# A change to a kernel

A Trainium2 kernel in Tile for eight cores. Each change is traced through the code before it is run; then its result is given, and at the end why.

## The inputs

From the reference program:

~~~python
D_MODEL = 1024
BATCH = 1
SEQ = 512
DEPTH = 1
GLA_HEADS = 4
GLA_DK = D_MODEL // 8
GLA_DV = D_MODEL // 4
GLA_GATE_RANK = 16
GLA_TAU = 16.0
GLA_CHUNK = 64
GLA_K_WIDTH = GLA_HEADS * GLA_DK
GLA_V_WIDTH = GLA_HEADS * GLA_DV
ATT_GROUPS = ((128, 1), (512, 4), (2048, 16))
ATT_HEADS_PER_GROUP = 8
ATT_HEAD_DIM = 64
ATT_BLOCK = 128
ROT_DIM = ATT_HEAD_DIM // 4
ROPE_THETA = 500000.0
ATT_QKV_WIDTH = len(ATT_GROUPS) * ATT_HEADS_PER_GROUP * ATT_HEAD_DIM
ATT_OUT_WIDTH = ATT_HEADS_PER_GROUP * ATT_HEAD_DIM
IN_SPLIT_SIZES = (GLA_K_WIDTH, GLA_K_WIDTH, GLA_V_WIDTH, GLA_V_WIDTH, GLA_GATE_RANK,
                  ATT_QKV_WIDTH, ATT_QKV_WIDTH, ATT_QKV_WIDTH, D_MODEL, D_MODEL)
IN_WIDTH = sum(IN_SPLIT_SIZES)
N_EXPERTS = 32
TOP_K = 4
EXPERT_FF = D_MODEL
SWIGLU_LIMIT = 7.0
SWIGLU_ALPHA = 1.702
MOE_BLOCK = 128
EPS = 1e-5
kernel_name = 'hybrid_gla_dilated_attn_moe'
_drawn_inputs = setup_float32
def setup_float32(seed: int = 0) -> dict:
    key = jax.random.key(0)
    ks = jax.random.split(key, 17)
    def nrm(k, shape, scale):
        return jax.random.normal(k, shape, jnp.float32) * scale
    return {
        'x': nrm(ks[0], (BATCH, SEQ, D_MODEL), 1.0),
        'norm_mix_g': 1.0 + nrm(ks[1], (DEPTH, D_MODEL), 0.02),
        'w_in': nrm(ks[2], (DEPTH, D_MODEL, IN_WIDTH), D_MODEL ** -0.5),
        'gla_gate_up': nrm(ks[3], (DEPTH, GLA_GATE_RANK, GLA_K_WIDTH), GLA_GATE_RANK ** -0.5),
        'gla_gate_bias': nrm(ks[4], (DEPTH, GLA_K_WIDTH), 0.1),
        'gla_norm_g': 1.0 + nrm(ks[5], (DEPTH, GLA_DV), 0.02),
        'w_branch_gla': nrm(ks[6], (DEPTH, GLA_V_WIDTH, D_MODEL), GLA_V_WIDTH ** -0.5),
        'w_branch_att': nrm(ks[7], (DEPTH, ATT_OUT_WIDTH, D_MODEL), ATT_OUT_WIDTH ** -0.5),
        'w_mix_out': nrm(ks[8], (DEPTH, D_MODEL, D_MODEL), D_MODEL ** -0.5),
        'norm_ffn_g': 1.0 + nrm(ks[9], (DEPTH, D_MODEL), 0.02),
        'router_w': nrm(ks[10], (DEPTH, D_MODEL, N_EXPERTS), D_MODEL ** -0.5),
        'router_b': nrm(ks[11], (DEPTH, N_EXPERTS), 0.01),
        'expert_w_gate_up': nrm(ks[12], (DEPTH, N_EXPERTS, D_MODEL, 2 * EXPERT_FF), D_MODEL ** -0.5),
        'expert_b_gate_up': nrm(ks[13], (DEPTH, N_EXPERTS, 2 * EXPERT_FF), 0.01),
        'expert_w_down': nrm(ks[14], (DEPTH, N_EXPERTS, EXPERT_FF, D_MODEL), EXPERT_FF ** -0.5),
        'expert_b_down': nrm(ks[15], (DEPTH, N_EXPERTS, D_MODEL), 0.01),
        'norm_final_g': 1.0 + nrm(ks[16], (D_MODEL,), 0.02),
    }
def setup_float32(seed=0):
    import zlib
    import numpy as np
    out = dict(_drawn_inputs(seed))
    spreads = {}
    factors = {'expert_b_gate_up': 8.0, 'expert_b_down': 8.0, 'norm_final_g': 2.859}
    for name, (base, spread) in spreads.items():
        noise = np.random.default_rng([zlib.crc32(name.encode()), seed]).standard_normal(out[name].shape)
        drawn = base * np.exp(spread * noise) if base else spread * noise
        out[name] = jnp.asarray(drawn.astype(out[name].dtype))
    for name, factor in factors.items():
        out[name] = (out[name] * factor).astype(out[name].dtype)
    return out
def setup_inputs():
    return {k: jnp.asarray(v).astype(jnp.bfloat16) for k, v in setup_float32(0).items()}
~~~

## The kernel

This version passes the check below. Parts that the changes do not touch are left out, as marked.

~~~python
import numpy as np
import ml_dtypes
from concourse import mybir
import concourse.bass as bass
BF = mybir.dt.bfloat16
F32 = mybir.dt.float32
FH = mybir.dt.float16
A = mybir.AluOpType
AF = mybir.ActivationFunctionType
RG = [list(range(8))]
EPS = 1e-5
CAP = 96
ALLC = ("core_a", "core_b", "hbm")
def input_shard_spec():
    return {
        "gla_gate_up": (None, None, ("core_a", "core_b")),
        "gla_gate_bias": (None, ("core_a", "core_b")),
        "gla_norm_g": (None, "hbm"),
        "w_branch_gla": (None, None, ALLC),
        "w_branch_att": (None, None, ALLC),
        "w_mix_out": (None, ALLC, None),
        "expert_w_gate_up": (None, ALLC, None, None),
        "expert_b_gate_up": (None, ALLC, None),
        "expert_w_down": (None, ALLC, None, None),
    }
def _tables():
    bf = ml_dtypes.bfloat16
    ident = np.eye(128, dtype=np.float32)
    ii = np.arange(128)
    NEG = -1e30
    q, k = ii[:, None], ii[None, :]
    g0 = np.concatenate([np.where(k >= q, 0.0, NEG), np.where(k <= q, 0.0, NEG)], 1)
    def dil(d):
        off = np.where((q - k) % d == 0, 0.0, NEG)
        dg = np.where(((q - k) % d == 0) & (k <= q), 0.0, NEG)
        return np.concatenate([off, off, off, dg], 1)
    masks = np.concatenate([g0, dil(4), dil(16)], 1)
    j, i = ii[:, None], ii[None, :]
    glam = ((j // 64 == i // 64) & (j <= i)).astype(np.float32)
    ustrict = (j < i).astype(np.float32)
    rot = np.zeros((128, 128), np.float32)
    for h in range(2):
        for m in range(8):
            rot[h * 64 + m + 8, h * 64 + m] = 1
            rot[h * 64 + m, h * 64 + m + 8] = 1
    cb = np.concatenate([rot, glam, ustrict, masks], 1).astype(bf)
    ident = ident.astype(bf)
    inv = 500000.0 ** (-np.arange(8, dtype=np.float32) * (2.0 / 16))
    ang = (np.arange(512, dtype=np.float32)[:, None] * inv[None, :]).astype(np.float32)
    c, s = np.cos(ang).T, np.sin(ang).T
    C = np.ones((64, 512), np.float32)
    S = np.zeros((64, 512), np.float32)
# ... lines 53 to 56 left out
    ct = np.tile(C, (2, 1)).astype(np.float16)
    st = np.tile(S, (2, 1)).astype(np.float32)
    return ident, cb, ct, st
def kernel(tc, ins, outs):
# ... lines 61 to 64 left out
    cb_d = nc.inline_tensor(cb_np, name="cb_tab")
# ... lines 66 to 70 left out
    w_in = ins["w_in"]
    def dma(o, i):
        return nc.sync.dma_start(out=o, in_=i)
    def tt(o, a, b, op, eng=None):
        return (eng or nc.vector).tensor_tensor(out=o, in0=a, in1=b, op=op)
    def ts(o, i, s1, op0, s2=None, op1=None, eng=None):
        kw = {} if op1 is None else dict(op1=op1)
        return (eng or nc.vector).tensor_scalar(out=o, in0=i, scalar1=s1, scalar2=s2, op0=op0, **kw)
    def stt(o, a, s, b, op0, op1, **kw):
        return nc.vector.scalar_tensor_tensor(out=o, in0=a, scalar=s, in1=b, op0=op0, op1=op1, **kw)
    def act(o, i, f, **kw):
        return nc.scalar.activation(out=o, in_=i, func=f, **kw)
    def mm(o, l, r, st, sp, **kw):
        return nc.tensor.matmul(o, lhsT=l, rhs=r, start=st, stop=sp, **kw)
    def exch(out_, in_, **kw):
        with tc.collective(replica_groups=RG, shared_outs=[out_], sems=1) as cc:
            (s,) = cc.sems
            inc = cc.remote_dma_broadcast_einops(out_, in_, remote_sem=s, **kw)
            return cc.wait_inc(s, inc, acquire=[out_]).ins
    import contextlib
    es = contextlib.ExitStack()
    with es:
        cst = es.enter_context(tc.sbuf_pool(name="cst", bufs=1))
# ... lines 94 to 98 left out
        def ps(shape=(128, 512), dt=F32):
            return pool[0].tile(list(shape), dt, tag="ps", name="ps")
        def bank(tag, bufs, esz):
            n = 2048 if tag == "t2" else {"b8": 8192, "b4": 4096, "t1": 1024}[tag]
            def f(shape, dt, name):
                return cst.tile(shape, dt, tag=tag, bufs=bufs, name=name)
            return f
        b8 = bank("b8", 2, 0)
        b4 = bank("b4", 4, 0)
        t2 = bank("t2", 5, 0)
        t1 = bank("t1", 3, 0)
        ones = cst.tile([128, 128], BF, name="ones")
        nc.vector.memset(ones[:], 1.0)
        xT = pe.tile([128, 8, 512], FH, name="xT")
        rmask = pe.tile([128, 512], BF, name="rmask")
        nc.vector.memset(rmask[:], 1.0)
        nc.vector.memset(rmask[:].rearrange("p (c i) -> p c i", i=64)[:, :, 0:1], 0.0)
        def warm(rhs, n):
            p = ps()
            for i in range(n):
                mm(p[:, 0:rhs.shape[-1]], ones[:], rhs, True, True)
        ident = cst.tile([128, 128], BF, name="ident")
        dma(ident[:], id_d[:])
        x_sb = pe.tile([128, 4, 1024], BF, name="x_sb", offset=0)
        for b in range(4):
            dma(x_sb[:, b, :], ins["x"][0, b * 128:(b + 1) * 128, :])
        vr = pe.tile([26, 128], BF, name="vr")
# ... lines 126 to 131 left out
        c64 = pid * 64
        def wload(dst, off, n):
            dma(dst, w_in[0, :, bass.ds(off, n)].rearrange("(k p) n -> p k n", p=128))
        R1 = 16384
        wV = pe.tile([128, 8, 464], BF, name="wV", offset=R1)
        wA = [pe.tile([128, 8, 128], BF, name="wA%d" % i, offset=R1 + 7424 + 2048 * i) for i in range(8)]
# ... lines 138 to 147 left out
        cb = cst.tile([128, 128], BF, name="ustr")
        rg = pe.tile([128, 256], BF, name="rg")
        dma(rg[:], cb_d[:, 0:256])
        rot, glam = rg[:, 0:128], rg[:, 128:256]
        ct = pe.tile([128, 512], FH, name="ct", offset=R2 + 2048)
        dma(ct[:], ct_d[:])
        st = pe.tile([128, 512], F32, name="st", offset=R2)
# ... lines 155 to 157 left out
        gup = pe.tile([16, 128], BF, name="gup")
# ... lines 159 to 161 left out
        masks = pe.tile([128, 1280], BF, name="masks")
# ... lines 163 to 167 left out
        xo = pe.tile([64, 1024], BF, name="xo")
# ... lines 169 to 177 left out
        rw_b = cst.tile([128, 8, 32], BF, name="rw_b")
        dma(rw_b[:], ins["router_w"][0].rearrange("(k p) n -> p k n", p=128))
        rb_b = cst.tile([64, 32], BF, name="rb_b")
        dma(rb_b[:], ins["router_b"][0:1, :].broadcast_to([64, 32]))
        bdn = cst.tile([32, 1024], BF, name="bdn")
        dma(bdn[:], ins["expert_b_down"][0])
        br = pe.tile([32, 256], BF, name="br")
        dma(br[:], ins["expert_b_gate_up"][0].rearrange("e (t n) -> (e t) n", n=256))
        def wsrc(e, i):
            return ins["expert_w_gate_up"][0, e, :, i * 1024:(i + 1) * 1024] if i < 2 else ins["expert_w_down"][0, e]
        def wtile(pool_, e, i, gate=None):
            t = pool_.tile([128, 8, 1024], BF, tag="w", name="w")
            src = wsrc(e, i)
            for q in range(4):
                if gate is not None:
                    with tc.issue_after(gate):
                        nc.gpsimd.tensor_copy(t[0:1, 2 * q, 0:1], ident[0:1, 0:1])
                dma(t[:, 2 * q:2 * q + 2], src[q * 256:(q + 1) * 256].rearrange("(k p) n -> p k n", p=128))
            return t
        wt = {}
# ... lines 198 to 200 left out
        identh = cst.tile([128, 128], FH, name="identh")
        mh1 = cst.tile([128, 1], F32, name="mh1")
        nc.vector.memset(mh1[:], -0.5)
        epst = cst.tile([128, 1], F32, name="epst")
        nc.vector.memset(epst[:], EPS)
        nc.scalar.preload_act_table_set("natural_log_exp_and_others")
        ssq = cst.tile([128, 4], F32, name="ssq")
        rss, xss, pts = [], [None] * 4, [None] * 4
        def x_sq(b):
            junk = pe.tile([128, 1024], BF, name="junk%d" % b, offset=12288 + 2048 * (b % 2))
            if b == 0:
                stt(junk[:], x_sb[:, b, :], 1.0, x_sb[:, b, :], A.mult, A.mult, accum_out=ssq[:, b:b + 1])
            else:
                act(junk[:], x_sb[:, b, :], AF.Square, accum_out=ssq[:, b:b + 1])
        def x_ts(b):
            rs = cst.tile([128, 1], F32, name="rs", bufs=4)
            ts(rs[:], ssq[:, b:b + 1], 1.0 / 1024, A.mult, EPS, A.add)
            nc.gpsimd.tensor_tensor(out=rs[:], in0=rs[:], in1=mh1[:], op=A.pow)
            rss.append(rs)
        def x_xs(b):
            xs = pe.tile([128, 1024], FH, name="xs%d" % b, offset=8192 + 2048 * (b % 2))
            ts(xs[:], x_sb[:, b, :], rss[b][:, 0:1], A.mult)
            p = ps(shape=(128, 1024), dt=FH)
            for k in range(8):
                nc.tensor.transpose(p[:, k * 128:(k + 1) * 128], xs[:, k * 128:(k + 1) * 128], identh[:])
            pts[b] = p
        def x_ev(b):
            pv = pts[b][:].rearrange("p (k j) -> p k j", k=8)
            tt(xT[:, 0:5, b * 128:(b + 1) * 128], pv[:, 0:5, :], gmix[:, 0:5].unsqueeze(2).broadcast_to([128, 5, 128]), A.mult)
            for k in range(5, 8):
                act(xT[:, k, b * 128:(b + 1) * 128], pv[:, k, :], AF.Copy, scale=gmix[:, k:k + 1])
        ET = mybir.EngineType
        with tc.manual_schedule(engines={ET.PE, ET.DVE, ET.Activation}):
# ... lines 234 to 239 left out
            vec = cst.tile([128, 26], F32, name="vec")
# ... lines 241 to 258 left out
        def proj(t):
            p = ps()
            for k in range(8):
                mm(p[:], wA[t][:, k, :], xT[:, k, :], k == 0, k == 7)
            return p
        roped = [None] * 3
        lows = [None] * 3
        def rope_tile(t):
            p = proj(t)
            raw = pe.tile([128, 512], FH, name="raw%d" % t, offset=R2 + 3072 + 1024 * (t % 2))
# ... lines 269 to 271 left out
            o = pe.tile([128, 512], FH, name="ro%d" % t)
            ta = pe.tile([128, 512], FH, name="ta")
# ... lines 274 to 276 left out
            lo = pe.tile([64, 512], FH, name="lo%d" % t)
# ... lines 278 to 280 left out
        avt = pe.tile([128, 4, 192], FH, name="avt")
        gvt = pe.tile([128, 4, 256], FH, name="gvt")
        glt = pe.tile([128, 4, 16], FH, name="glt")
# ... lines 284 to 293 left out
        glrT = pe.tile([16, 512], FH, name="glrT", offset=12288)
# ... lines 295 to 297 left out
        s32 = lambda name, i: pe.tile([128, 512], F32, name=name, offset=2048 * i)
# ... lines 299 to 305 left out
        lnb = cst.tile([128, 1], F32, name="lnb")
        nc.vector.memset(lnb[:], float(np.log(128.0 ** -0.5)))
        dec = pe.tile([128, 8], F32, name="dec")
# ... lines 309 to 315 left out
        qe = pe.tile([128, 512], BF, name="qe")
        ke = pe.tile([128, 512], BF, name="ke")
        kd = pe.tile([128, 512], BF, name="kd")
        ysa = t1([64, 512], FH, "ysa")
        oh = []
        def gla_k():
            p = proj(4)
            tt(ke[:], p[:], e2[:], A.mult)
            tt(kd[:].rearrange("p (c i) -> p c i", i=64), ke[:].rearrange("p (c i) -> p c i", i=64),
               dec[:].unsqueeze(2).broadcast_to([128, 8, 64]), A.mult)
            p = proj(3)
            tt(qe[:], p[:], e1[:], A.mult)
        def gla_state():
# ... lines 329 to 331 left out
            kdt = pe.tile([128, 4, 128], BF, name="kdt")
# ... lines 333 to 337 left out
            at = pe.tile([128, 512], BF, name="at")
# ... lines 339 to 342 left out
            stb = pe.tile([128, 7, 256], BF, name="stb", offset=12288)
            for n in range(7):
# ... lines 345 to 349 left out
                stf = pe.tile([128, 256], F32, name="stf", bufs=2)
# ... lines 351 to 365 left out
        def sigm(o, z, tmp):
            ts(tmp, z, -80.0, A.max)
            act(tmp, tmp, AF.Exp, scale=-1.0)
            act(tmp, tmp, AF.Ln, bias=1.0)
            act(o, tmp, AF.Exp, scale=-1.0)
        s32b = lambda name: pe.tile([128, 512], F32, name=name, offset={"gz": R1 + 7424 + 6144, "gs": R1 + 7424 + 8192, "rsd": R2, "gt": R2 + 3072}[name])
        gs, gz = s32b("gs"), s32b("gz")
        def gla_gr():
            p = proj(5)
            ts(gz[:], p[:], gng, A.mult)
            sigm(gs[:], p[:], gs[:])
            tt(gz[:], gz[:], gs[:], A.mult)
        def gla_out():
            ssp = ps()
            for half in (1, 0):
                sq = pe.tile([128, 512], BF, name="sq%d" % half, offset=R1 + 5120 + 1024 * half)
# ... lines 382 to 387 left out
            ysg = pe.tile([128, 512], FH, name="ysg")
# ... lines 389 to 392 left out
        def att(qb):
# ... lines 394 to 397 left out
            mx = pe.tile([128, 8], F32, name="mx", bufs=2)
            pr = pe.tile([128, 1280], FH, name="pr%d" % qb, offset=R1 + 2560 * (qb % 2))
            done = []
            base = 0
            for pi, gs_ in enumerate(parts):
                sc = pool[0].tile([128, 1024], F32, tag="sc", bufs=2, name="sc")
# ... lines 404 to 430 left out
            prT = pe.tile([128, 10, 128], FH, name="prT%d" % qb, offset=R1 + 7424 + 2560 * (qb % 2))
# ... lines 432 to 446 left out
        def gates():
            for t in (6, 7):
                p = proj(t)
                z = cst.tile([128, 512], FH, name="sg%d" % t)
                zt = s32b("gt")
                sigm(z[:], p[:], zt[:])
                sgs.append(z)
# ... lines 454 to 470 left out
        for two in range(2):
            nc.tensor.transpose(p[:, two * 32:two * 32 + 32], br[:, bass.ds(two, 128, step=2)], ident[0:32, 0:32])
        bgu = cst.tile([128, 2, 4, 8], F32, name="bgu")
        nc.vector.tensor_copy(bgu[:].rearrange("p a b c -> p (a b c)"), p[:, 0:64])
        rw = cst.tile([128, 8, 32], F32, name="rw")
        tt(rw[:], rw_b[:], gffn.unsqueeze(2).broadcast_to([128, 8, 32]), A.mult, eng=nc.gpsimd)
        rbf = cst.tile([64, 32], F32, name="rbf")
        nc.gpsimd.tensor_copy(rbf[:], rb_b[:])
        pe_cm.__exit__(None, None, None)
        wp2 = es.enter_context(tc.sbuf_pool(name="wp2", bufs=5, reuse_waits="tile"))
        wt[order[3]] = wtile(wp2, *order[3])
        wt[order[4]] = wtile(wp2, *order[4], gate=m1)
# ... lines 483 to 491 left out
        mga = cst.tile([128, 512], F32, name="mga")
# ... lines 493 to 495 left out
        for hf in range(2):
# ... lines 497 to 510 left out
        wt[order[5]] = wtile(wp2, *order[5], gate=m2)
        hT = cst.tile([128, 512], F32, name="hT")
        hnTb = t1([128, 512], FH, "hnTb")
        sp_ = ps()
        lp = ps()
        for hf in range(2):
            s_ = slice(hf * 256, hf * 256 + 256)
            hp = ps()
            mm(hp[:, 0:256], ident[:], xoT[:, s_], True, False)
            for s in range(8):
                mm(hp[:, 0:256], identh[:], rcv2[hf][:, s, :], False, s == 7)
            nc.vector.tensor_copy(hT[:, s_], hp[:, 0:256])
            sq2 = cst.tile([128, 256], BF, name="sq2", bufs=2)
            act(sq2[:], hT[:, s_], AF.Square)
            nc.vector.tensor_copy(hnTb[:, s_], hT[:, s_])
            for k in range(4):
                mm(sp_[0:64, 0:1], sq2[:, k * 64:(k + 1) * 64], ones[:, 0:1], hf == 0 and k == 0, hf == 1 and k == 3)
            for k in range(4):
                kk = hf * 4 + k
                mm(lp[0:64, 0:32], hT[:, kk * 64:(kk + 1) * 64], rw[:, kk, :], kk == 0, kk == 7)
        def rstd_of(sp, nm_):
            r = cst.tile([64, 1], F32, name=nm_)
            ts(r[:], sp[0:64, 0:1], 1.0 / 1024, A.mult, EPS, A.add)
            nc.gpsimd.tensor_tensor(out=r[:], in0=r[:], in1=mh1[0:64, :], op=A.pow)
            return r
        r2 = rstd_of(sp_, "r2")
# ... lines 537 to 541 left out
        lg = cst.tile([64, 32], F32, name="lg")
        stt(lg[:], lp[0:64, 0:32], r2[:, 0:1], rbf[:], A.mult, A.add)
        mx8 = cst.tile([64, 8], F32, name="mx8")
        nc.vector.max(out=mx8[:], in_=lg[:])
        nm = cst.tile([64, 1], F32, name="nm")
        ts(nm[:], mx8[:, 0:1], -1.0, A.mult)
        gex = cst.tile([64, 32], F32, name="gex")
        act(gex[:], lg[:], AF.Exp, bias=nm[:, 0:1])
        gsum = cst.tile([64, 2], F32, name="gsum")
        nc.vector.memset(mx8[:, 4:8], 3.0e38)
        lg2 = cst.tile([64, 32], F32, name="lg2")
        nc.vector.match_replace(out=lg2[:], in_to_replace=mx8[:], in_values=lg[:], imm_value=-3.0e38)
        msk = cst.tile([64, 32], F32, name="msk")
# ... lines 555 to 557 left out
        gd = cst.tile([64, 32], F32, name="gd")
        ts(gd[:], gex[:], gsum[:, 1:2], A.mult)
        ga = cst.tile([128, 4, 4], F32, name="ga")
        exch(ga[:], gd[:], rearrange="R (j p) (S e) -> S (R p) j e", sizes=dict(j=4, p=16))
        warm(hnTb[:], 16)
        hn_all = cst.tile([128, 4, 1024], FH, name="hn_all")
        m3 = exch(hn_all[:], hnk[:], repeat="R (j p) f -> S (R p) j f", sizes=dict(j=4, p=16))
        for n_ in range(6, 8):
            wt[order[n_]] = wtile(wp2, *order[n_], gate=m3)
        gdb = cst.tile([64, 32], BF, name="gdb")
        nc.vector.tensor_copy(gdb[:], gd[:])
        p = ps(dt=BF)
        nc.tensor.transpose(p[0:32, 0:64], gdb[:], ident[0:64, 0:64])
        gdT = cst.tile([32, 64], BF, name="gdT")
        nc.vector.tensor_copy(gdT[:], p[0:32, 0:64])
        pqs = [pool[0].tile([128, 1024], F32, tag="sc", bufs=2, name="pq%d" % i) for i in range(2)]
        for t_ in pqs:
            nc.vector.memset(t_[:], 0.0)
        for n_ in range(8, 12):
            wt[order[n_]] = wtile(wp if n_ < 11 else wp2, *order[n_])
        mk = cst.tile([128, 16], BF, name="mk")
        gav = ga[:].rearrange("p j e -> p (j e)")
        ts(mk[:], gav, 0.0, A.is_gt)
        pp = ps()
        mm(pp[:, 0:16], ustr[:], mk[:], True, False, skip_group_check=True)
        for sh in (1, 2, 3):
            mm(pp[:, 4 * sh:16], ones[:], mk[:, 0:16 - 4 * sh], False, False, skip_group_check=True)
        pos = cst.tile([128, 16], F32, name="pos")
        ts(pos[:], mk[:], -10000.0, A.mult, 10000.0, A.add)
        tt(pos[:], pos[:], pp[:, 0:16], A.add)
        for j in range(4):
            mm(pp[:, 16:20], ones[:], mk[:, 4 * j:4 * j + 4], False, j == 3, skip_group_check=True)
        cnt = cst.tile([1, 4], mybir.dt.int32, name="cnt")
        ts(cnt[:], pp[0:1, 16:20], 1.0, A.max, float(CAP), A.min)
        thr = cst.tile([1, 4, 5], F32, name="thr")
        for i in range(5):
            ts(thr[:, :, i], pp[0:1, 16:20], float(CAP * (i + 1)), A.is_gt)
        npf = cst.tile([1, 5], F32, name="npf")
        nc.vector.tensor_reduce(out=npf[:, 0:4], in_=thr[:], op=A.add, axis=mybir.AxisListType.X)
        nc.vector.tensor_reduce(out=npf[:, 4:5], in_=npf[:, 0:4], op=A.add, axis=mybir.AxisListType.X)
        npi = cst.tile([1, 5], mybir.dt.int32, name="npi")
        iot = cst.tile([128, CAP], FH, name="iot")
        nc.gpsimd.iota(iot[:], pattern=[[1, CAP]], base=0, channel_multiplier=0, allow_small_or_imprecise_dtypes=True)
        P = cst.tile([128, 4, 4, CAP], FH, name="P")
        for e in range(4):
            for j in range(4):
                ts(P[:, j, e, :], iot[:], pos[:, j * 4 + e:j * 4 + e + 1], A.is_equal)
        xg = b8([128, 8, 4, CAP], BF, "xg")
        for eh in range(2):
            for k in range(8):
                p = ps()
                for j in range(4):
                    mm(p[:, 0:2 * CAP], hn_all[:, j, k * 128:(k + 1) * 128], P[:, j, 2 * eh:2 * eh + 2, :].rearrange("p e s -> p (e s)"), j == 0, j == 3)
                o = xg[:, k, 2 * eh:2 * eh + 2, :].rearrange("p e s -> p (e s)")
                if k % 2:
                    ts(o, p[:, 0:2 * CAP], gffn[:, k:k + 1], A.mult)
                else:
                    act(o, p[:, 0:2 * CAP], AF.Copy, scale=gffn[:, k:k + 1])
        srs = [nc.tensor.shape_register(e) for e in range(4)]
        regs = [nc.tensor.value_load(cnt[0:1, e:e + 1], min_val=1, max_val=CAP) for e in range(4)]
        nc.tensor.move_shape(srs, [((1, regs[e]), (1, 1), (1, 1), (1, 1)) for e in range(4)])
        PT = [t2([CAP, 2, 512], FH, "PT") for _ in range(2)]
        ysb = b8([CAP, 4, 1024], BF, "ysb")
        def pgt(e, dst=None):
            pgm = cst.tile([128, 4, CAP], FH, name="pgm", bufs=2)
            for j in range(4):
                c = j * 4 + e
                ts(pgm[:, j, :], iot[:], pos[:, c:c + 1], A.is_equal, gav[:, c:c + 1], A.mult)
            p = ps(dt=FH)
            for j in range(4):
                nc.tensor.transpose(p[0:CAP, j * 128:(j + 1) * 128], pgm[:, j, :], identh[:])
            nc.scalar.copy(PT[e // 2][:, e % 2, :] if dst is None else dst, p[0:CAP, :])
        def gate_up(e, w=None, xs_=None):
            aT = []
            dyn = (lambda ap: ap.shape_from_register(srs[e])) if w is None else (lambda ap: ap)
            w = w or [wt[e, 0], wt[e, 1]]
            xs_ = xg[:, :, e, :] if xs_ is None else xs_
            for q in range(2):
                pq = pqs[q]
                for two in (0, 1):
                    for f in range(4):
                        ft = q * 4 + f
                        for k in range(8):
                            mm(dyn(pq[:, two * 512 + f * CAP:two * 512 + (f + 1) * CAP]), w[q][:, k, bass.ds(f * 256 + two, 128, step=2)], dyn(xs_[:, k, :]), k == 0, k == 7)
                pgu = [pq[:, 0:512], pq[:, 512:1024]]
                m_ = lambda name, bufs: cst.tile([128, 4, CAP], FH if name != "ub" else BF, name=name, tag=name, bufs=bufs)
                pv = lambda p: p[:, 0:4 * CAP].rearrange("p (f s) -> p f s", f=4)
                bb = lambda two: bgu[:, two, e, q * 4:q * 4 + 4].unsqueeze(2).broadcast_to([128, 4, CAP])
                gb = cst.tile([128, 4, CAP], F32, name="gb", bufs=1)
                tt(gb[:], pv(pgu[0]), bb(0), A.add)
                ts(gb[:], gb[:], 7.0, A.min)
                gl = m_("gl", 2)
                act(gl[:], gb[:], AF.Sigmoid, scale=1.702)
                ub = cst.tile([128, 4, CAP], F32, name="ub", bufs=1)
                tt(ub[:], pv(pgu[1]), bb(1), A.add)
                ts(ub[:], ub[:], 7.0, A.min, -7.0, A.max)
                a_ = m_("aT", 4)
                tt(gb[:], gb[:], gl[:], A.mult)
                stt(a_[:], ub[:], 1.0, gb[:], A.add, A.mult)
                aT.append(a_)
            return aT
        def down(e, aT, w=None, dst=None):
            w = w or wt[e, 2]
            dst = ysb[:, e, :] if dst is None else dst
            for hh in range(2):
                p = ps()
                for f in range(8):
                    last = mm(p[0:CAP, :], aT[f // 4][:, f % 4, :], w[:, f, hh * 512:(hh + 1) * 512], f == 0, f == 7)
                cp = nc.scalar.copy if hh else nc.vector.tensor_copy
                cp(dst[:, hh * 512:(hh + 1) * 512], p[0:CAP, :])
            return last.ins
        prev = None
        for e in range(4):
            cur = gate_up(e)
            pgt(e)
            if prev is not None:
                late = down(e - 1, prev)
            prev = cur
        npc = nc.gpsimd.tensor_copy(npi[:], npf[:])
        tc.add_manual_dep(npc.ins, late.name, mybir.DependencyInfo(mybir.DependencyClass.Sync, mybir.DependencyReason.DATA), reason="late")
        nov = nc.values_load(npi[0:1, 4:5], min_val=0, max_val=20)
        down(3, prev)
        acc = b8([128, 8, 512], BF, "acc")
        nc.vector.memset(acc[:], 0.0)
        with tc.If(nov > 0):
            xf = t2([128, 8, CAP], BF, "xf")
            yf = t2([CAP, 1024], BF, "yf")
            PTf = t1([CAP, 512], FH, "PTf")
            af = t2([128, 8, CAP], FH, "af")
            Pf = cst.tile([128, 4, CAP], FH, name="pgm", bufs=2)
            Pg = cst.tile([128, 4, CAP], FH, name="pgm", bufs=2)
            gb = cst.tile([128, 4, CAP], F32, name="gb", bufs=1)
            ub = cst.tile([128, 4, CAP], F32, name="ub", bufs=1)
            gl = cst.tile([128, 4, CAP], FH, name="gl", tag="gl", bufs=2)
            wg = wp.tile([128, 8, 1024], BF, tag="w", name="w")
            wd = wp.tile([128, 8, 1024], BF, tag="w", name="w")
            pgc = cst.tile([128, 8], F32, name="pgc")
            posc, gatc = pgc[:, 0:4], pgc[:, 4:8]
            sel = lambda t, e: t.rearrange("p (j e) -> p j e", e=4)[:, :, bass.ds(e, 1)]
            with tc.For_i(0, 4, 1) as e:
                np_e = nc.values_load(npi[0:1, bass.ds(e, 1)], min_val=0, max_val=5)
                nc.vector.tensor_copy(posc.unsqueeze(2), sel(pos[:], e))
                nc.vector.tensor_copy(gatc.unsqueeze(2), sel(gav, e))
                with tc.For_i(0, np_e, 1):
                    dma(wd[:], ins["expert_w_down"][0, bass.ds(e, 1)].rearrange("o (k p) n -> p (o k) n", p=128))
                    ts(posc, posc, -float(CAP), A.add)
                    for j in range(4):
                        ts(Pf[:, j, :], iot[:], posc[:, j:j + 1], A.is_equal)
                        ts(Pg[:, j, :], iot[:], posc[:, j:j + 1], A.is_equal, gatc[:, j:j + 1], A.mult)
                    with tc.For_i(0, 2, 1) as kh:
                        for k in range(4):
                            p = ps()
                            for j in range(4):
                                mm(p[:, 0:CAP], hn_all[:, j, bass.ds(kh * 512 + k * 128, 128)], Pf[:, j, :], j == 0, j == 3)
                            ts(xf[:, bass.ds(kh * 4 + k, 1), :].rearrange("p o s -> p (o s)"), p[:, 0:CAP], gffn[:, bass.ds(kh * 4 + k, 1)], A.mult)
                    with tc.For_i(0, 2, 1) as q:
                        dma(wg[:], ins["expert_w_gate_up"][0, bass.ds(e, 1), :, bass.ds(q * 1024, 1024)].rearrange("o (k p) n -> p (o k) n", p=128))
                        pq = pqs[0]
                        for two in (0, 1):
                            for f in range(4):
                                for k in range(8):
                                    mm(pq[:, two * 512 + f * CAP:two * 512 + (f + 1) * CAP], wg[:, k, bass.ds(f * 256 + two, 128, step=2)], xf[:, k, :], k == 0, k == 7)
                        pv = lambda p: p[:, 0:4 * CAP].rearrange("p (f s) -> p f s", f=4)
                        bgv = bgu[:].rearrange("p a e t -> p a (e t)")
                        bb = lambda two: bgv[:, two, bass.ds(e * 8 + q * 4, 4)].unsqueeze(2).broadcast_to([128, 4, CAP])
                        tt(gb[:], pv(pq[:, 0:512]), bb(0), A.add)
                        ts(gb[:], gb[:], 7.0, A.min)
                        act(gl[:], gb[:], AF.Sigmoid, scale=1.702)
                        tt(ub[:], pv(pq[:, 512:1024]), bb(1), A.add)
                        ts(ub[:], ub[:], 7.0, A.min, -7.0, A.max)
                        tt(gb[:], gb[:], gl[:], A.mult)
                        stt(af[:, bass.ds(q * 4, 4), :], ub[:], 1.0, gb[:], A.add, A.mult)
                    p = ps(dt=FH)
                    for j in range(4):
                        nc.tensor.transpose(p[0:CAP, j * 128:(j + 1) * 128], Pg[:, j, :], identh[:])
                    nc.scalar.copy(PTf[:], p[0:CAP, :])
                    for hh in range(2):
                        p = ps()
                        for f in range(8):
                            mm(p[0:CAP, :], af[:, f, :], wd[:, f, hh * 512:(hh + 1) * 512], f == 0, f == 7)
                        nc.scalar.copy(yf[:, hh * 512:(hh + 1) * 512], p[0:CAP, :])
                    for k in range(8):
                        p = ps()
                        mm(p[:], yf[:, k * 128:(k + 1) * 128], PTf[:], True, True)
                        tt(acc[:, k, :], acc[:, k, :], p[:], A.add)
        rcv4 = []
        for hf in range(2):
            snd4 = b4([128, 8, 4, 64], BF, "snd4")
            for d in range(4):
                k = hf * 4 + d
                p = ps()
                for e in range(4):
                    mm(p[:], ysb[:, e, k * 128:(k + 1) * 128], PT[e // 2][:, e % 2, :], e == 0, e == 3)
                src = p[:].rearrange("p (j r q) -> p j r q", j=4, r=8)
                dst = snd4[:, :, d, :].rearrange("p r (j q) -> p j r q", j=4)
                tt(dst, src, acc[:, k, :].rearrange("p (j r q) -> p j r q", j=4, r=8), A.add)
            r_ = b4([128, 8, 256], BF, "rcv4")
            exch(r_[:], snd4[:].rearrange("p r d j -> p r (d j)"), rearrange="R p S f -> S p R f")
            rcv4.append(r_)
        h2b = t1([128, 512], BF, "h2b")
        sp4 = ps()
        for hf in range(2):
            s_ = slice(hf * 256, hf * 256 + 256)
            fp = ps()
            for k in range(4):
                kk = hf * 4 + k
                mm(fp[:, k * 64:(k + 1) * 64], bdn[:, kk * 128:(kk + 1) * 128], gdT[:], k == 0, False, skip_group_check=True)
            for s in range(8):
                mm(fp[:, 0:256], ident[:], rcv4[hf][:, s, :], False, s == 7, skip_group_check=True)
            h2 = cst.tile([128, 256], F32, name="h2", bufs=1)
            tt(h2[:], fp[:, 0:256], hT[:, s_], A.add)
            sq4 = cst.tile([128, 256], BF, name="sq2", bufs=2)
            act(sq4[:], h2[:], AF.Square)
            v3 = lambda ap: ap.rearrange("p (k j) -> p k j", k=4)
            tt(v3(h2b[:, s_]), v3(h2[:]), gfin[:, hf * 4:hf * 4 + 4].unsqueeze(2).broadcast_to([128, 4, 64]), A.mult)
            for k in range(4):
                mm(sp4[0:64, 0:1], sq4[:, k * 64:(k + 1) * 64], ones[:, 0:1], hf == 0 and k == 0, hf == 1 and k == 3)
        r4 = rstd_of(sp4, "r4")
        p = ps(shape=(128, 1024), dt=BF)
        for k in range(8):
            nc.tensor.transpose(p[0:64, k * 128:(k + 1) * 128], h2b[:, k * 64:(k + 1) * 64], ident[:])
        ob = t2([64, 1024], BF, "ob")
        for hf in range(2):
            s_ = slice(hf * 512, hf * 512 + 512)
            if hf:
                ts(ob[:, s_], p[0:64, s_], r4[:, 0:1], A.mult)
            else:
                act(ob[:, s_], p[0:64, s_], AF.Copy, scale=r4[:, 0:1])
            oall = b4([128, 4, 512], BF, "oall")
            exch(oall[:], ob[:, s_], repeat="R (j p) f -> S (R p) j f", sizes=dict(j=4, p=16))
            for j in range(4):
                eng = nc.sync if j % 2 else nc.scalar
                eng.dma_start(out=out[0].rearrange("(r j p) f -> j r p f", r=8, j=4)[j, :, :, s_], in_=oall[:, j, :])
~~~

## The check

Each version is built for the chip and then run in the instruction-level simulator with its race detector on. The run must end, and the outputs must be finite and agree with the reference within bounds. A version can fail by a data race, a semaphore race, a deadlock, NaN or inf, wrong values, a read of memory that it has not written, or a refusal by the build. The simulator fills memory that was never written with NaN and refuses most reads of bytes that still belong to an earlier tile. Tile gives a tile its slot at its first write; tiles of one tag take their slots in the order in which the code first writes them, while other ready work may be reordered; a deadlock over slots is found when the kernel is built.

## Change 1, to the kernel above

~~~diff
--- before.py
+++ after.py
@@ -38,12 +38,13 @@
     j, i = ii[:, None], ii[None, :]
     glam = ((j // 64 == i // 64) & (j <= i)).astype(np.float32)
     ustrict = (j < i).astype(np.float32)
+    gsel = np.concatenate([(ii[None, :64] == (jj * 16 + ii % 16)[:, None]) for jj in range(4)], 1).astype(np.float32)
     rot = np.zeros((128, 128), np.float32)
     for h in range(2):
         for m in range(8):
             rot[h * 64 + m + 8, h * 64 + m] = 1
             rot[h * 64 + m, h * 64 + m + 8] = 1
-    cb = np.concatenate([rot, glam, ustrict, masks], 1).astype(bf)
+    cb = np.concatenate([rot, glam, ustrict, masks, gsel], 1).astype(bf)
     ident = ident.astype(bf)
     inv = 500000.0 ** (-np.arange(8, dtype=np.float32) * (2.0 / 16))
     ang = (np.arange(512, dtype=np.float32)[:, None] * inv[None, :]).astype(np.float32)
@@ -522,7 +523,7 @@
             nc.vector.tensor_copy(hT[:, s_], hp[:, 0:256])
             sq2 = cst.tile([128, 256], BF, name="sq2", bufs=2)
             act(sq2[:], hT[:, s_], AF.Square)
-            nc.vector.tensor_copy(hnTb[:, s_], hT[:, s_])
+            tt(hnTb[:, s_].rearrange("p (k j) -> p k j", k=4), hT[:, s_].rearrange("p (k j) -> p k j", k=4), gffn[:, hf * 4:hf * 4 + 4].unsqueeze(2).broadcast_to([128, 4, 64]), A.mult)
             for k in range(4):
                 mm(sp_[0:64, 0:1], sq2[:, k * 64:(k + 1) * 64], ones[:, 0:1], hf == 0 and k == 0, hf == 1 and k == 3)
             for k in range(4):
@@ -570,6 +571,12 @@
         nc.tensor.transpose(p[0:32, 0:64], gdb[:], ident[0:64, 0:64])
         gdT = cst.tile([32, 64], BF, name="gdT")
         nc.vector.tensor_copy(gdT[:], p[0:32, 0:64])
+        gfr = t2([64, 1024], BF, "gfr")
+        dma(gfr[:], ins["norm_final_g"].rearrange("(o d) -> o d", o=1).broadcast_to([64, 1024]))
+        gsel = t1([128, 256], BF, "gsel")
+        dma(gsel[:], cb_d[:, 1664:1920])
+        idf = t1([128, 128], F32, "idf")
+        nc.gpsimd.tensor_copy(idf[:], ident[:])
         pqs = [pool[0].tile([128, 1024], F32, tag="sc", bufs=2, name="pq%d" % i) for i in range(2)]
         for t_ in pqs:
             nc.vector.memset(t_[:], 0.0)
@@ -589,6 +596,24 @@
             mm(pp[:, 16:20], ones[:], mk[:, 4 * j:4 * j + 4], False, j == 3, skip_group_check=True)
         cnt = cst.tile([1, 4], mybir.dt.int32, name="cnt")
         ts(cnt[:], pp[0:1, 16:20], 1.0, A.max, float(CAP), A.min)
+        iot = cst.tile([128, CAP], FH, name="iot")
+        nc.gpsimd.iota(iot[:], pattern=[[1, CAP]], base=0, channel_multiplier=0, allow_small_or_imprecise_dtypes=True)
+        P = cst.tile([128, 4, 4, CAP], FH, name="P")
+        for e in range(4):
+            for j in range(4):
+                ts(P[:, j, e, :], iot[:], pos[:, j * 4 + e:j * 4 + e + 1], A.is_equal)
+        srs = [nc.tensor.shape_register(e) for e in range(4)]
+        regs = [nc.tensor.value_load(cnt[0:1, e:e + 1], min_val=1, max_val=CAP) for e in range(4)]
+        nc.tensor.move_shape(srs, [((1, regs[e]), (1, 1), (1, 1), (1, 1)) for e in range(4)])
+        xg = b8([128, 8, 4, CAP], BF, "xg")
+        for e in range(4):
+            for kh in range(2):
+                p = ps()
+                for k in range(4):
+                    for j in range(4):
+                        mm(p[:, k * CAP:(k + 1) * CAP].shape_from_register(srs[e]), hn_all[:, j, (kh * 4 + k) * 128:(kh * 4 + k + 1) * 128], P[:, j, e, :].shape_from_register(srs[e]), j == 0, j == 3)
+                cp = nc.vector.tensor_copy if kh else nc.scalar.copy
+                cp(xg[:, kh * 4:kh * 4 + 4, e, :], p[:, 0:4 * CAP].rearrange("p (k s) -> p k s", k=4))
         thr = cst.tile([1, 4, 5], F32, name="thr")
         for i in range(5):
             ts(thr[:, :, i], pp[0:1, 16:20], float(CAP * (i + 1)), A.is_gt)
@@ -596,26 +621,6 @@
         nc.vector.tensor_reduce(out=npf[:, 0:4], in_=thr[:], op=A.add, axis=mybir.AxisListType.X)
         nc.vector.tensor_reduce(out=npf[:, 4:5], in_=npf[:, 0:4], op=A.add, axis=mybir.AxisListType.X)
         npi = cst.tile([1, 5], mybir.dt.int32, name="npi")
-        iot = cst.tile([128, CAP], FH, name="iot")
-        nc.gpsimd.iota(iot[:], pattern=[[1, CAP]], base=0, channel_multiplier=0, allow_small_or_imprecise_dtypes=True)
-        P = cst.tile([128, 4, 4, CAP], FH, name="P")
-        for e in range(4):
-            for j in range(4):
-                ts(P[:, j, e, :], iot[:], pos[:, j * 4 + e:j * 4 + e + 1], A.is_equal)
-        xg = b8([128, 8, 4, CAP], BF, "xg")
-        for eh in range(2):
-            for k in range(8):
-                p = ps()
-                for j in range(4):
-                    mm(p[:, 0:2 * CAP], hn_all[:, j, k * 128:(k + 1) * 128], P[:, j, 2 * eh:2 * eh + 2, :].rearrange("p e s -> p (e s)"), j == 0, j == 3)
-                o = xg[:, k, 2 * eh:2 * eh + 2, :].rearrange("p e s -> p (e s)")
-                if k % 2:
-                    ts(o, p[:, 0:2 * CAP], gffn[:, k:k + 1], A.mult)
-                else:
-                    act(o, p[:, 0:2 * CAP], AF.Copy, scale=gffn[:, k:k + 1])
-        srs = [nc.tensor.shape_register(e) for e in range(4)]
-        regs = [nc.tensor.value_load(cnt[0:1, e:e + 1], min_val=1, max_val=CAP) for e in range(4)]
-        nc.tensor.move_shape(srs, [((1, regs[e]), (1, 1), (1, 1), (1, 1)) for e in range(4)])
         PT = [t2([CAP, 2, 512], FH, "PT") for _ in range(2)]
         ysb = b8([CAP, 4, 1024], BF, "ysb")
         def pgt(e, dst=None):
@@ -628,7 +633,7 @@
                 nc.tensor.transpose(p[0:CAP, j * 128:(j + 1) * 128], pgm[:, j, :], identh[:])
             nc.scalar.copy(PT[e // 2][:, e % 2, :] if dst is None else dst, p[0:CAP, :])
         def gate_up(e, w=None, xs_=None):
-            aT = []
+            aT, late = [], None
             dyn = (lambda ap: ap.shape_from_register(srs[e])) if w is None else (lambda ap: ap)
             w = w or [wt[e, 0], wt[e, 1]]
             xs_ = xg[:, :, e, :] if xs_ is None else xs_
@@ -636,11 +641,11 @@
                 pq = pqs[q]
                 for two in (0, 1):
                     for f in range(4):
-                        ft = q * 4 + f
                         for k in range(8):
-                            mm(dyn(pq[:, two * 512 + f * CAP:two * 512 + (f + 1) * CAP]), w[q][:, k, bass.ds(f * 256 + two, 128, step=2)], dyn(xs_[:, k, :]), k == 0, k == 7)
+                            m_i = mm(dyn(pq[:, two * 512 + f * CAP:two * 512 + (f + 1) * CAP]), w[q][:, k, bass.ds(f * 256 + two, 128, step=2)], dyn(xs_[:, k, :]), k == 0, k == 7)
+                late = late or m_i.ins
                 pgu = [pq[:, 0:512], pq[:, 512:1024]]
-                m_ = lambda name, bufs: cst.tile([128, 4, CAP], FH if name != "ub" else BF, name=name, tag=name, bufs=bufs)
+                m_ = lambda name, bufs: cst.tile([128, 4, CAP], FH if name == "gl" else BF, name=name, tag=name, bufs=bufs)
                 pv = lambda p: p[:, 0:4 * CAP].rearrange("p (f s) -> p f s", f=4)
                 bb = lambda two: bgu[:, two, e, q * 4:q * 4 + 4].unsqueeze(2).broadcast_to([128, 4, CAP])
                 gb = cst.tile([128, 4, CAP], F32, name="gb", bufs=1)
@@ -655,35 +660,42 @@
                 tt(gb[:], gb[:], gl[:], A.mult)
                 stt(a_[:], ub[:], 1.0, gb[:], A.add, A.mult)
                 aT.append(a_)
-            return aT
-        def down(e, aT, w=None, dst=None):
-            w = w or wt[e, 2]
-            dst = ysb[:, e, :] if dst is None else dst
-            for hh in range(2):
-                p = ps()
-                for f in range(8):
-                    last = mm(p[0:CAP, :], aT[f // 4][:, f % 4, :], w[:, f, hh * 512:(hh + 1) * 512], f == 0, f == 7)
-                cp = nc.scalar.copy if hh else nc.vector.tensor_copy
-                cp(dst[:, hh * 512:(hh + 1) * 512], p[0:CAP, :])
-            return last.ins
+            return aT, late
+        def down(e, aT, sc=None):
+            w = wt[e, 2]
+            yT = t2([128, 8, CAP], BF, "yT")
+            for h in range(2):
+                p = ps() if sc is None else sc[0][:, h * 512:(h + 1) * 512]
+                for d in range(4):
+                    dt = h * 4 + d
+                    for f in range(8):
+                        mm(p[:, d * CAP:(d + 1) * CAP].shape_from_register(srs[e]), w[:, f, dt * 128:(dt + 1) * 128], aT[f // 4][:, f % 4, :].shape_from_register(srs[e]), f == 0, f == 7)
+                cp = nc.scalar.copy if h else nc.vector.tensor_copy
+                cp(yT[:, h * 4:h * 4 + 4, :].rearrange("p d s -> p (d s)"), p[:, 0:4 * CAP])
+            for h in range(2):
+                p = ps() if sc is None else sc[1][:, h * 512:(h + 1) * 512]
+                for d in range(4):
+                    mm(p[0:CAP, d * 128:(d + 1) * 128], yT[:, h * 4 + d, :], ident[:], True, True)
+                cp = nc.scalar.copy if h else nc.vector.tensor_copy
+                cp(ysb[:, e, h * 512:(h + 1) * 512], p[0:CAP, :])
         prev = None
         for e in range(4):
-            cur = gate_up(e)
+            cur, late = gate_up(e)
             pgt(e)
             if prev is not None:
-                late = down(e - 1, prev)
+                down(e - 1, prev)
             prev = cur
         npc = nc.gpsimd.tensor_copy(npi[:], npf[:])
         tc.add_manual_dep(npc.ins, late.name, mybir.DependencyInfo(mybir.DependencyClass.Sync, mybir.DependencyReason.DATA), reason="late")
         nov = nc.values_load(npi[0:1, 4:5], min_val=0, max_val=20)
-        down(3, prev)
-        acc = b8([128, 8, 512], BF, "acc")
-        nc.vector.memset(acc[:], 0.0)
+        acc = b8([128, 4, 1024], BF, "acc")
+        nc.vector.memset(acc[:, 0:2], 0.0)
+        nc.gpsimd.memset(acc[:, 2:4], 0.0)
         with tc.If(nov > 0):
-            xf = t2([128, 8, CAP], BF, "xf")
-            yf = t2([CAP, 1024], BF, "yf")
+            xf = b4([128, 8, CAP], BF, "xf")
+            yf = b4([CAP, 1024], BF, "yf")
             PTf = t1([CAP, 512], FH, "PTf")
-            af = t2([128, 8, CAP], FH, "af")
+            af = b4([128, 8, CAP], FH, "af")
             Pf = cst.tile([128, 4, CAP], FH, name="pgm", bufs=2)
             Pg = cst.tile([128, 4, CAP], FH, name="pgm", bufs=2)
             gb = cst.tile([128, 4, CAP], F32, name="gb", bufs=1)
@@ -709,7 +721,7 @@
                             p = ps()
                             for j in range(4):
                                 mm(p[:, 0:CAP], hn_all[:, j, bass.ds(kh * 512 + k * 128, 128)], Pf[:, j, :], j == 0, j == 3)
-                            ts(xf[:, bass.ds(kh * 4 + k, 1), :].rearrange("p o s -> p (o s)"), p[:, 0:CAP], gffn[:, bass.ds(kh * 4 + k, 1)], A.mult)
+                            nc.vector.tensor_copy(xf[:, bass.ds(kh * 4 + k, 1), :].rearrange("p o s -> p (o s)"), p[:, 0:CAP])
                     with tc.For_i(0, 2, 1) as q:
                         dma(wg[:], ins["expert_w_gate_up"][0, bass.ds(e, 1), :, bass.ds(q * 1024, 1024)].rearrange("o (k p) n -> p (o k) n", p=128))
                         pq = pqs[0]
@@ -738,51 +750,61 @@
                         nc.scalar.copy(yf[:, hh * 512:(hh + 1) * 512], p[0:CAP, :])
                     for k in range(8):
                         p = ps()
-                        mm(p[:], yf[:, k * 128:(k + 1) * 128], PTf[:], True, True)
-                        tt(acc[:, k, :], acc[:, k, :], p[:], A.add)
+                        o_ = acc[:, k // 2, k % 2 * 512:k % 2 * 512 + 512]
+                        mm(p[:], PTf[:, k // 2 * 128:k // 2 * 128 + 128], yf[:, k % 2 * 512:k % 2 * 512 + 512], True, True)
+                        tt(o_, o_, p[:], A.add)
         rcv4 = []
+        pc = [ps() for _ in range(4)]
+        def comb(p, j, es_, hf, st, sp):
+            for e in es_:
+                mm(p[:], PT[e // 2][:, e % 2, j * 128:(j + 1) * 128], ysb[:, e, hf * 512:(hf + 1) * 512], st and e == es_[0], sp and e == es_[-1])
+        for j in range(4):
+            comb(pc[j], j, (0, 1, 2), 0, True, False)
+        for j in range(4):
+            mm(pc[j][:], ident[:], acc[:, j, 0:512], False, False)
+        down(3, prev, pqs)
         for hf in range(2):
-            snd4 = b4([128, 8, 4, 64], BF, "snd4")
-            for d in range(4):
-                k = hf * 4 + d
-                p = ps()
-                for e in range(4):
-                    mm(p[:], ysb[:, e, k * 128:(k + 1) * 128], PT[e // 2][:, e % 2, :], e == 0, e == 3)
-                src = p[:].rearrange("p (j r q) -> p j r q", j=4, r=8)
-                dst = snd4[:, :, d, :].rearrange("p r (j q) -> p j r q", j=4)
-                tt(dst, src, acc[:, k, :].rearrange("p (j r q) -> p j r q", j=4, r=8), A.add)
-            r_ = b4([128, 8, 256], BF, "rcv4")
-            exch(r_[:], snd4[:].rearrange("p r d j -> p r (d j)"), rearrange="R p S f -> S p R f")
+            snd4 = b4([128, 4, 512], BF, "snd4")
+            for j in range(4):
+                if hf == 0:
+                    p = pc[j]
+                    comb(p, j, (3,), 0, False, True)
+                else:
+                    p = ps()
+                    comb(p, j, (0, 1, 2, 3), 1, True, j > 1)
+                    if j < 2:
+                        mm(p[:], ident[:], acc[:, j, 512:1024], False, True)
+                if hf and j > 1:
+                    tt(snd4[:, j, :], p[:], acc[:, j, 512:1024], A.add)
+                else:
+                    (nc.vector.tensor_copy if j % 2 else nc.scalar.copy)(snd4[:, j, :], p[:])
+            r_ = b4([128, 4, 512], BF, "rcv4")
+            exch(r_[:], snd4[:], rearrange="R (S p) j f -> S (R p) j f", sizes=dict(p=16))
             rcv4.append(r_)
-        h2b = t1([128, 512], BF, "h2b")
-        sp4 = ps()
+        ob = t2([64, 1024], BF, "ob")
+        ss4 = cst.tile([64, 4], F32, name="ss4")
+        fps = []
         for hf in range(2):
-            s_ = slice(hf * 256, hf * 256 + 256)
+            s_ = slice(hf * 512, hf * 512 + 512)
             fp = ps()
+            fps.append(fp)
+            mm(fp[0:64, :], gdT[:], bdn[:, s_], True, False)
             for k in range(4):
                 kk = hf * 4 + k
-                mm(fp[:, k * 64:(k + 1) * 64], bdn[:, kk * 128:(kk + 1) * 128], gdT[:], k == 0, False, skip_group_check=True)
-            for s in range(8):
-                mm(fp[:, 0:256], ident[:], rcv4[hf][:, s, :], False, s == 7, skip_group_check=True)
-            h2 = cst.tile([128, 256], F32, name="h2", bufs=1)
-            tt(h2[:], fp[:, 0:256], hT[:, s_], A.add)
-            sq4 = cst.tile([128, 256], BF, name="sq2", bufs=2)
-            act(sq4[:], h2[:], AF.Square)
-            v3 = lambda ap: ap.rearrange("p (k j) -> p k j", k=4)
-            tt(v3(h2b[:, s_]), v3(h2[:]), gfin[:, hf * 4:hf * 4 + 4].unsqueeze(2).broadcast_to([128, 4, 64]), A.mult)
-            for k in range(4):
-                mm(sp4[0:64, 0:1], sq4[:, k * 64:(k + 1) * 64], ones[:, 0:1], hf == 0 and k == 0, hf == 1 and k == 3)
-        r4 = rstd_of(sp4, "r4")
-        p = ps(shape=(128, 1024), dt=BF)
-        for k in range(8):
-            nc.tensor.transpose(p[0:64, k * 128:(k + 1) * 128], h2b[:, k * 64:(k + 1) * 64], ident[:])
-        ob = t2([64, 1024], BF, "ob")
+                mm(fp[0:64, k * 128:(k + 1) * 128], hT[:, kk * 64:(kk + 1) * 64], idf[:], False, False)
         for hf in range(2):
             s_ = slice(hf * 512, hf * 512 + 512)
-            if hf:
-                ts(ob[:, s_], p[0:64, s_], r4[:, 0:1], A.mult)
-            else:
-                act(ob[:, s_], p[0:64, s_], AF.Copy, scale=r4[:, 0:1])
+            for j in range(4):
+                mm(fps[hf][0:64, :], gsel[:, j * 64:(j + 1) * 64], rcv4[hf][:, j, :], False, j == 3)
+            act(ob[:, s_], fps[hf][0:64, :], AF.Square, scale=1.0 / 32, accum_out=ss4[:, hf:hf + 1])
+            if hf == 0:
+                ts(ss4[:, 2:3], ss4[:, 0:1], EPS, A.add)
+        tt(ss4[:, 3:4], ss4[:, 1:2], ss4[:, 2:3], A.add)
+        r4 = cst.tile([64, 1], F32, name="r4")
+        nc.gpsimd.tensor_tensor(out=r4[:], in0=ss4[:, 3:4], in1=mh1[0:64, :], op=A.pow)
+        for hf in range(2):
+            s_ = slice(hf * 512, hf * 512 + 512)
+            stt(ob[:, s_], fps[hf][0:64, :], r4[:, 0:1], gfr[:, s_], A.mult, A.mult)
             oall = b4([128, 4, 512], BF, "oall")
             exch(oall[:], ob[:, s_], repeat="R (j p) f -> S (R p) j f", sizes=dict(j=4, p=16))
             for j in range(4):
~~~

### Trace

1. The diff, hunk by hunk.
   - `_tables`: `gsel` [128, 256] is appended to `cb`.
   - `hnTb` now carries `gffn`.
   - New tiles `gfr` (t2), `gsel` and `idf` (t1).
   - The `iot`, `P` and `srs` code moves ahead of `thr`. The `xg` loop now writes register-shaped matmuls into `ps()` banks, four 96-column blocks per bank.
   - `gate_up`: `aT` becomes BF, and `late` is a gate_up matmul.
   - `down`: register-shaped products into `ps()` or `pqs`, copied to `yT` (t2), then transposed by an identity matmul into `ysb`.
   - `acc` becomes [128, 4, 1024]. `xf`, `yf`, `af` move to b4, and the overflow loop drops its `gffn` factor and writes token-major.
   - The combine holds four `ps` tiles in `pc`, runs `down(3, prev, pqs)` between, and sends token-major `snd4`.
   - The final stage is rebuilt in [64, 512] banks with `gsel`, `idf`, `ss4` and `gfr`.

2. Table offset. `rot`, `glam` and `ustrict` are 128 columns each, and `masks` is 256 + 512 + 512 = 1280. The sum is 1664, so `cb_d[:, 1664:1920]` is exactly `gsel`. Entry (row i, column c, block jj) is 1 where c = jj*16 + i%16. With row = 16R + p, that adds over the eight sources R into row jj*16 + p. `out` uses `"(r j p) f"` with p = 16, which agrees.

3. Gain `gffn`. `hnTb` is scaled as [128, 4, 64] by `gffn[:, hf*4:hf*4+4]`. `xg` and `xf` both lose the factor, so it is applied once. The router still multiplies `hT` by `rw`, which carries the gain itself. The lines that build `hnk` from `hnTb` are left out. Nothing printed applies the gain twice.

4. Register-shaped `xg`. `srs[e]` has shape ((1, regs[e]), ...), with `regs[e]` from `cnt`, which is between 1 and 96. The matmul writes `p[:, k * CAP:(k + 1) * CAP].shape_from_register(srs[e])`, that is columns k*96 to k*96 + cnt[e] - 1. The registers are loaded before the loop, and `cnt` is written by `ts(cnt[:], ...)` before that, so the operands exist.
   First trip, e = 0, kh = 0, with cnt = 64 for illustration: k = 0 writes columns 0–63, k = 1 writes 96–159, k = 2 writes 192–255, k = 3 writes 288–351. The copy then reads `p[:, 0:4 * CAP]`, columns 0–383. Columns 64–95, 160–191, 256–287 and 352–383 have no writer in this tile. Does a line fill them?

5. Search for a filler. `p = ps()` is a fresh tile with tag "ps". No memset on it stands between `ps()` and the copy. The only zero fill nearby is `for t_ in pqs: nc.vector.memset(t_[:], 0.0)`, which covers the two "sc" tiles that gate_up writes by register, not a "ps" bank. The matmul's start flag gives no help: the Trainium skill's PSUM page states that `first_mm` clears written bits and not data, and that bytes the matmul does not write keep their old data. So the gap columns hold what an earlier "ps" tile left, or nothing.

6. Could the gap be empty, with every cnt equal to 96? 512 tokens times 4 choices over 32 experts is 2048, a mean of 64 per expert. All 32 reaching 96 would need 3072. Hence some core has an expert with cnt below 96, on every schedule. The old `xg` code wrote all 192 columns it read, because it used no register shape; that property is lost here.

7. Would the gap be harmless in value? Extra `xg` columns are not read by gate_up, since `dyn(xs_[:, k, :])` stops at cnt. That bears on the result only. The copy itself still reads bytes that belong to an earlier tile or were never written, which the check refuses.

8. `down` for e = 0..2 repeats it: `p = ps()`, register-shaped products, then `p[:, 0:4 * CAP]` is copied to `yT`. The gap is again unwritten, and here `yT[:, h * 4 + d, :]` is used at full 96 width, so it goes on into `ysb`. For e = 3 the banks are `pqs`, already memset, so gap bytes are written bytes of that same tile; that call is closed by the memset line.

9. Accumulation groups in one bank. In `xg`, k's group is complete (j = 0..3) before k + 1 starts, so the bank-wide clearing of bits does no damage. In `fp`, the start matmul covers all 512 columns of rows 0–63 and later ones accumulate. `pc[j]` starts full width with e = 0. These hold.

10. Slots. b8: `xg`, `ysb`, then `acc` in `xg`'s slot, whose last reader gate_up(3) comes before `acc` in code; `down(3)` reads only `aT` and weights. t1: `gsel` and `idf` stay to the end, leaving one for `PTf` once `hnTb` is released. t2: `gfr` and two `PT` stay, leaving two for four `yT` and `ob`, each `yT` released after its transposes. The four "ps" tiles in `pc` are held while `down(3)` takes only `pqs`, so it asks for no further bank. The number of "ps" buffers is left out. `pp` stays live until `thr`, across the `xg` loop, which allocates and frees one bank per trip; with more than one buffer that advances.

11. Remaining operands. The GpSimd memset and `idf` copy touch SBUF only. `stt` in the last loop has one PSUM input, `fps[hf]`, and SBUF `gfr`. `ss4` sums mean squares: scale 1/32 squared is 1/1024, EPS is added once, and both halves are summed before the power. `idf` is F32 against F32 `hT`.

12. Weighing. The first fault met is the `xg` copy of `p[:, 0:4 * CAP]` after matmuls that fill only cnt columns per 96-column block of an unzeroed "ps" bank; it is certain on some core for any schedule. The same fault in `down` comes later. The forecast is a refused read of bytes not written by this tile, with NaN as the less likely form if a bank was never used.

Verdict before the run: it reads memory that it has not written, or goes out of bounds (chance of passing: 8 in 100).

### Result

The version was refused by the build.

~~~text
AssertionError: this matmul with shape_from_register operands is refused. Verified on hardware, with 128 partitions in rhs and in out at tile_position (0, 0): bf16 without a perf_mode; fp8 DoubleRow / DoubleRowSwInterleave without is_transpose. Got perf_mode=None, rhs dtype float16, 128 partitions in rhs and 128 in out at (0, 0), is_transpose=false on TRN2
~~~

## Trying a fix

The build takes register-shaped operands with 128 partitions at (0, 0) and no perf_mode only in bf16, and got rhs dtype float16. In the new `xg` loop rhs is `P[:, j, e, :].shape_from_register(srs[e])`, and `P` is FH; the old loop used full-width `P`. Adding the register shape set this off. The other such rhs, `xg` in `gate_up` and `aT` in `down`, are BF. `P` holds only 0 and 1, exact in bf16, so its tile is the place to mend. The refusal also hid the gap of steps 4 and 8: both full-width copies of `p[:, 0:4 * CAP]` follow matmuls that write only `cnt` columns per 96-column block. A repair needs a BF `P` and, in both places, a zero fill of the fresh "ps" bank.

~~~diff
--- before.py
+++ after.py
@@ -599,5 +599,5 @@
         iot = cst.tile([128, CAP], FH, name="iot")
         nc.gpsimd.iota(iot[:], pattern=[[1, CAP]], base=0, channel_multiplier=0, allow_small_or_imprecise_dtypes=True)
-        P = cst.tile([128, 4, 4, CAP], FH, name="P")
+        P = cst.tile([128, 4, 4, CAP], BF, name="P")
         for e in range(4):
             for j in range(4):
@@ -610,4 +610,5 @@
             for kh in range(2):
                 p = ps()
+                nc.vector.memset(p[:, 0:4 * CAP], 0.0)
                 for k in range(4):
                     for j in range(4):
@@ -667,4 +668,6 @@
             for h in range(2):
                 p = ps() if sc is None else sc[0][:, h * 512:(h + 1) * 512]
+                if sc is None:
+                    nc.vector.memset(p[:, 0:4 * CAP], 0.0)
                 for d in range(4):
                     dt = h * 4 + d
~~~

A BF `P` meets the dtype named in the message, and the memsets follow the pattern that `pqs` already uses, so every copied column has a writer. No tile grows. The main risks are that the build may also object to `hn_all` staying FH as lhsT, and that `pc` needs four "ps" banks whose count is left out. The partial-width accumulation into `fp` is new as well. Passing is more likely than not. Chance of passing: 66 in 100.

The patched version passed the check.

The run confirms that the build accepts a BF `P` beside FH `hn_all` as lhsT, and that the "ps" banks suffice; the patched version was not run on a chip. The patch cures the fault for the check and keeps the whole change. No run tested the BF `P` without the memsets, so the sentence above that a repair needs them is reasoned from the code and not shown by a run. They add 8 fills in the `xg` loop and 6 in `down`, and each bank's first matmul must wait for its fill. The printed code shows no further place to mend.

## Why change 1 failed

The rule that decides the case comes from the message: without a perf_mode, the build accepts a register-shaped matmul of this layout only with a bf16 moving operand. What protected these lines before was the fixed shape: `P` was already FH, but its matmul wrote `p[:, 0:2 * CAP]`, and only `gate_up` used a register shape, on a BF `xg`.

On a chip. The build refuses this version, so no program exists and nothing reaches a chip.

The trace in hindsight. Step 4 stopped short. It quoted the matmul with `.shape_from_register(srs[e])` and closed with "so the operands exist", having checked only the register values and their order. The dtype of `P` was never read against the instruction. Step 11 reviewed "Remaining operands" but not this one. Step 12 named the `xg` copy as the first fault met and forecast a refused read, while the build refuses the matmul itself before anything is run.

The printed code gave a clue: `FH if name != "ub" else BF` became `FH if name == "gl" else BF`, which turned `aT` to BF exactly where `down` began to use it as a register-shaped rhs. Step 1 noted "`aT` becomes BF", and no step asked why, nor whether `P`, newly register-shaped too, was still FH.

The gap columns of steps 4 to 8 are real in the printed code, but the build stopped first, so no run shows their outcome. The patched version fills those columns in the same tile before the matmuls, so its pass does not show what the gap alone would have done.

To carry over. When a change gives a fixed-shape matmul a register shape, check the dtype of its moving operand, the partitions, the tile position and the perf_mode against what the builder accepts for that form (here the dtype had to be bf16, not float16), as well as whether the register values and the columns read afterwards are written.
